# A change to a kernel

A Trainium2 kernel in raw Bass. Each change is traced through the code before it is run; then its result is given, and at the end why.

## The inputs

From the reference program:

~~~python
D_MODEL = 1024
BATCH = 1
SEQ = 256
DEPTH = 2
F32 = jnp.float32
EPS = 1e-6
MEM_LEN = 256
MAX_POS_OFFSET = 1024
SSM_WIDTH = 512
SSM_GROUP = 16
SSM_GROUPS = SSM_WIDTH // SSM_GROUP
SSM_STATE = 64
DT_MIN = 1e-3
DT_MAX = 1e-1
ATT_HEAD_DIM = 64
ATT_SLOTS = 4
DIL_PAIRS = ((128, 1), (512, 4), (2048, 16))
N_DIL = len(DIL_PAIRS)
ATT_HEADS = ATT_SLOTS * N_DIL
ATT_WIDTH = ATT_HEADS * ATT_HEAD_DIM
ATT_OUT = ATT_SLOTS * ATT_HEAD_DIM
BLOCK = 128
ROPE_THETA = 10000.0
X_HEADS = 4
X_HEAD_DIM = 128
X_WIDTH = X_HEADS * X_HEAD_DIM
N_BRANCH = 3
IN_COLS = SSM_WIDTH + 3 * ATT_WIDTH + X_WIDTH + N_BRANCH * D_MODEL
D_FF = 2816
N_EXPERTS = 8
TOP_K = 2
D_FF_EXPERT = 3584
N_DENSE = (DEPTH + 1) // 2
N_MOE = DEPTH // 2
kernel_name = 'hybrid_s5_dilated_memory_moe_block'
~~~

The reference program's inputs, by name, type and shape:

~~~text
x: float32 [1, 256, 1024]
mem: float32 [1, 256, 1024]
positions: int32 [1, 256]
norm_mix: float32 [2, 1024]
w_in: float32 [2, 1024, 6400]
ssm_a_re: float32 [2, 32, 64]
ssm_a_im: float32 [2, 32, 64]
ssm_log_dt: float32 [2, 32]
ssm_b_re: float32 [2, 32, 64, 16]
ssm_b_im: float32 [2, 32, 64, 16]
ssm_c_re: float32 [2, 32, 16, 64]
ssm_c_im: float32 [2, 32, 16, 64]
ssm_d: float32 [2, 512]
ssm_w_glu: float32 [2, 512, 1024]
w_ssm_out: float32 [2, 512, 1024]
att_q_norm: float32 [2, 64]
att_k_norm: float32 [2, 64]
w_att_out: float32 [2, 256, 1024]
norm_mem: float32 [2, 1024]
w_mem_kv: float32 [2, 1024, 1024]
mem_q_norm: float32 [2, 128]
mem_k_norm: float32 [2, 128]
w_mem_out: float32 [2, 512, 1024]
w_o: float32 [2, 1024, 1024]
norm_ffn: float32 [2, 1024]
ffn_w_gate: float32 [1, 1024, 2816]
ffn_w_up: float32 [1, 1024, 2816]
ffn_w_down: float32 [1, 2816, 1024]
moe_w_router: float32 [1, 1024, 8]
moe_w_gate: float32 [1, 8, 1024, 3584]
moe_w_up: float32 [1, 8, 1024, 3584]
moe_w_down: float32 [1, 8, 3584, 1024]
~~~

## The kernel

This version passes the check below. Parts that the changes do not touch are left out, as marked.

~~~python
import math
from contextlib import ExitStack
import numpy as np
import concourse.bass as bass
from concourse import mybir
F32 = mybir.dt.float32
F32R = mybir.dt.float32r
I32 = mybir.dt.int32
ALU = mybir.AluOpType
ACT = mybir.ActivationFunctionType
AX = mybir.AxisListType
P = 128
BANK = 512
NEG = -1e30
EPS = 1e-6
TWO_PI = 2 * math.pi
ROUND = 1.5 * 2.0 ** 23
ROUND_FINE = ROUND * 2.0 ** -14
PI_A = 6.28125
PI_B = float(np.float32(np.round((TWO_PI - PI_A) * 2 ** 22) / 2 ** 22))
PI_C = float(np.float32(TWO_PI - PI_A - PI_B))
def decoder_trunk(nc, x_in, mem_in, positions, norm_mix, w_in, a_re, a_im, log_dt, b_re, b_im,
# ... lines 23 to 25 left out
    _, SEQ, D = x_in.shape
    MEM = mem_in.shape[1]
    L = norm_mix.shape[0]
    C = SEQ // P
    KD = D // P
    COLS = w_in.shape[2]
    GROUPS, STATE = a_re.shape[1:]
    GCH = b_re.shape[3]
    SSM = GROUPS * GCH
    KS = SSM // P
    NJ = GROUPS * STATE // P
    HD = g_q.shape[1]
    SLOTS = w_att_out.shape[1] // HD
    DIL = (1, 4, 16)
    SPAN = 128
    NG = len(DIL)
    HEADS = NG * SLOTS
    AW = HEADS * HD
    XD = g_mq.shape[1]
    XW = w_mem_kv.shape[2] // 2
    XH = XW // XD
    Q0, K0, V0, MQ0, GATE0 = SSM, SSM + AW, SSM + 2 * AW, SSM + 3 * AW, SSM + 3 * AW + XW
    FF = ffn_gate.shape[2]
    NE = router.shape[2]
    FE = moe_gate.shape[3]
    assert SEQ == MEM == 2 * P and 2 * STATE == P and L == 2 and HD == 64 and XD == P
    TILE = 2048
    KT = TILE // BANK
    R = 3
    RM = 6
    H = 3
    KV_TILES, IN_FULL = 4, COLS // BANK
    MIX_TILES = KV_TILES + 2 * IN_FULL + 1 + 2 + 2 + 1 + 2 + 4
    NF = FF // 256
    FFN_TILES = 3 * NF
    NFE = FE // BANK
    MOE_TILES = 6 * NFE
# ... lines 63 to 66 left out
    def sem(name):
        if name not in sems:
            sems[name] = ctx.enter_context(nc.semaphore(name))
        return sems[name]
    def buffers(stack):
        return lambda name, shape, dt=F32: stack.enter_context(nc.sbuf_tensor(name, shape, dt))
    with ctx:
        sb = buffers(ctx)
        ps = ctx.enter_context(nc.psum_tensor("ps", [P, 8, BANK], F32))
# ... lines 76 to 79 left out
        ident = sb("ident", [P, P])
        ones = sb("ones", [P, P])
        before = sb("before", [P, P])
        ramp_i = sb("ramp_i", [P, SEQ], I32)
        ramp = sb("ramp", [P, SEQ])
# ... lines 85 to 124 left out
        first = ExitStack()
# ... lines 126 to 145 left out
        ffn = ExitStack()
        fb = buffers(ffn)
        hi = fb("hi", [P, H, TILE], F32R)
        lo = fb("lo", [P, H, TILE], F32R)
        aT_hi = fb("aT_hi", [P, BANK], F32R)
        aT_lo = fb("aT_lo", [P, BANK], F32R)
        gate_act = fb("gate_act", [P, BANK])
        act_out = fb("act_out", [P, BANK])
        dense_only = ExitStack()
        hT_hi = buffers(dense_only)("hT_hi", [P, KD, SEQ], F32R)
        hT_lo = buffers(dense_only)("hT_lo", [P, KD, SEQ], F32R)
        dense_only.close()
        xe = fb("xe", [P, KD, P])
        xe_hi = fb("xe_hi", [P, KD, P], F32R)
        xe_lo = fb("xe_lo", [P, KD, P], F32R)
        y_e = fb("y_e", [P, D])
        disp = fb("disp", [P, C, P])
        comb = fb("comb", [P, C, P])
        combT = fb("combT", [P, C * P])
        rt = fb("rt", [P, KD, NE])
        lg = fb("lg", [P, C, NE])
        cmp_ = fb("cmp", [P, 2, C, NE, NE])
        tie = fb("tie", [P, NE, NE])
        sel = fb("sel", [P, C, NE])
        gate = fb("gate", [P, C, NE])
        slot_of = fb("slot_of", [P, C, NE + 1])
        rstat = fb("rstat", [P, 8])
        most = fb("most", [P, 1], I32)
        ffn.close()
        def flat(t):
            names = "abcd"[:len(t.shape) - 1]
            return t[:].rearrange(f"p {' '.join(names)} -> p ({' '.join(names)})")
        def spread(a, axis, n):
            a = a.unsqueeze(axis)
            shape = list(a.shape)
            shape[axis] = n
            return a.to_broadcast(shape)
        def gmask(c, g):
            o = NG * P * c + g * (c + 1) * P
            return mask[:, o:o + (c + 1) * P]
        ADD_BANKS = (3, 6, 7, 2)
# ... lines 187 to 201 left out
        def blocks(w, k0, k1, n0, n1):
            return w[k0 * P:k1 * P, n0:n1].rearrange("(k p) n -> p k n", p=P)
# ... lines 204 to 218 left out
        COL_TILES = 2 + IN_FULL + 1 + 2 + 3 * 2 + 2
        def tile_uses():
            uses, col, mid = [], 0, 0
            for count, per_column in ((KV_TILES, 2), (2 * IN_FULL, 2), (1, 1), (2, 1), (2, 1), (1, 0.5), (2, 1), (4, 2)):
                for i in range(count):
                    if per_column == 2 and i % 2 == 0:
                        mid += 1
                        uses.append(("middle_tiles_used", mid))
                    else:
                        col += 2 if per_column == 0.5 else 1
                        uses.append(("columns_done", col))
            assert col == COL_TILES and len(uses) == MIX_TILES
            return uses, mid
        USES, MIDDLE = tile_uses()
        ATT_UNITS = C * SLOTS
        UNITS = ATT_UNITS + C * XH // 2
        VISIT_PARTS = (2, 1) * (NJ // 4)
        SSM_COLS = 2 + sum(VISIT_PARTS) // 2
        FILL = [(t, i) for t in range(SSM_COLS + 1, IN_FULL) for i in range(2)][1:] + [(IN_FULL, 0), ("glu", 0), ("glu", 1)]
        assert (SSM_COLS - 1) * BANK >= GATE0 and len(FILL) <= UNITS
        BATCHES = (("ssm", 1), ("b", 2), ("c", 2), ("h", KD // 2), ("u", KS // 2), ("qk", HEADS // 2), ("mem_qk", XH),
                   ("ssm_out", KS // 2), ("att_out", 1), ("mem_out", XH // 2), ("merged", KD // 2), ("ffn", KD // 2))
        def batches_to(l, name):
            n = KD // 2 + l * sum(b for _, b in BATCHES)
            for key, b in BATCHES:
                n += b
                if key == name:
                    return n
# ... lines 247 to 249 left out
        N_SMALL = 7
        BASE = [0, MIX_TILES + FFN_TILES]
# ... lines 252 to 254 left out
        def _(sp):
            def load(n, src, shift=0):
                if n >= R:
                    i = n - R if n < BASE[1] + R else n - R - BASE[1]
                    if MIX_TILES <= i and n < BASE[1] + R:
                        sp.wait_ge(sem("lo_ready"), i - MIX_TILES + 1 + R * shift)
                    else:
                        name, count = USES[i]
                        sp.wait_ge(sem(name), count + (0 if n < BASE[1] + R else {"columns_done": COL_TILES}.get(name, MIDDLE)))
                v = ring[:, n % R, :].rearrange("p (k n) -> p k n", n=src.shape[2])
                sp.dma_start(v, src).then_inc(full[n % R], 16)
# ... lines 266 to 285 left out
                    def gate_tile(w, f):
                        return w[0][:, bass.ds(f * 256, 256)].rearrange("(k p) n -> p k n", p=P)
                    def down_tile(f):
                        return ffn_down[0][bass.ds(f * 256, 256), :].rearrange("(k p) n -> p k n", p=P)
# ... lines 290 to 300 left out
            sp.wait_ge(sem("probsT_ready"), L * UNITS)
            def load_e(c, src, turn, first=False):
                if not first:
                    sp.wait_ge(sem("lo_ready"), FFN_TILES + RM * (turn - 1) + c % RM + 1)
                v = ring_e[:, c % RM, :].rearrange("p (k n) -> p k n", n=src.shape[2])
                sp.dma_start(v, src).then_inc(full_e[c % RM], 16)
            def moe_src(e, f, i):
                w = (moe_gate, moe_gate, moe_up, moe_up)[i]
                src = w[0].rearrange("e k n -> (e k) n")[
                    bass.ds(e * D + (i % 2) * KT * P, KT * P), bass.ds(f * BANK, BANK)]
                return src.rearrange("(k p) n -> p k n", p=P)
            def moe_down_src(e, f, i):
                src = moe_down[0].rearrange("e k n -> (e k) n")[
                    bass.ds(e * FE + f * BANK + i * 2 * P, 2 * P), :]
                return src.rearrange("(k p) n -> p k n", p=P)
            def expert_loads(e, turn0, first):
                for i in range(4):
                    load_e(i, moe_src(e, 0, i), turn0, first)
# ... lines 319 to 348 left out
            def chain(ins):
                n[0] += 1
                ins.then_inc(built, 1)
                pool.wait_ge(built, n[0])
# ... lines 353 to 370 left out
            def rsqrt_mean(dst, src, count, of, done):
                pool.wait_ge(*of)
                chain(nc.gpsimd.tensor_scalar(src, src, 1.0 / count, EPS, ALU.mult, ALU.add))
                nc.gpsimd.tensor_tensor(dst, src, half_neg[:, 0:src.shape[1]], ALU.pow).then_inc(done, 1)
# ... lines 375 to 388 left out
        def _(pe):
            tr = [0]
            used = [0]
            def batch(ins, wait=None):
                if wait:
                    pe.wait_ge(*wait)
                if tr[0] >= 4:
                    pe.wait_ge(sem("transposed_used"), tr[0] - 3)
                col = 0
                for a in ins:
                    o = ps[0:a.shape[1], 4 + tr[0] % 4, col:col + a.shape[0]]
                    last = nc.tensor.transpose(o, a, ident[0:a.shape[0], 0:a.shape[0]])
                    col += a.shape[0]
                tr[0] += 1
                last.then_inc(sem("transposed"), 1)
            def tile(n, width=BANK):
                pe.wait_ge(full[n % R], 16 * (n // R + 1))
                return ring[:, n % R, :].rearrange("p (k n) -> p k n", n=width)
# ... lines 407 to 422 left out
            def columns(n, tiles, lhs, k_tile, width=BANK):
                for i in range(tiles):
                    part(n, i, tiles, lhs, k_tile, width)
            def mixer(l):
# ... lines 427 to 506 left out
                def blocks_of(u):
                    return 4 if u >= ATT_UNITS else NG * (u // SLOTS + 1)
                def transpose_probs(u):
                    for b in range(blocks_of(u)):
                        nc.tensor.transpose(ps[:, 6 + b // 4, b % 4 * P:(b % 4 + 1) * P],
                                            pr[:, u % 2, b * P:(b + 1) * P], ident[:])
# ... lines 513 to 585 left out
                for k in range(0, KD, 2):
                    batch([h[:, c, (k + i) * P:(k + i + 1) * P] for i in range(2) for c in range(C)],
                          (sem("h_ready"), 2 * l + 3))
            def split_product(o, x_hi, x_lo, w_hi, w_lo, first, end):
                nc.tensor.matmul(o, x_hi, w_hi, start=first, stop=False, skip_group_check=True)
                nc.tensor.matmul(o, x_hi, w_lo, start=False, stop=False, skip_group_check=True)
                return nc.tensor.matmul(o, x_lo, w_hi, start=False, stop=end, skip_group_check=True)
            def split_tile(m, width, shift=0):
                pe.wait_ge(sem("lo_ready"), m + 1 + shift)
                return (hi[:, m % H, :].rearrange("p (k n) -> p k n", n=width),
                        lo[:, m % H, :].rearrange("p (k n) -> p k n", n=width))
            def dense():
                def hidden(bank, m, shift):
                    w_hi, w_lo = split_tile(m, 256, shift)
                    for c in range(C):
                        for k in range(KD):
                            last = split_product(ps[:, bank, c * 256:(c + 1) * 256], hT_hi[:, k, c * P:(c + 1) * P],
                                                 hT_lo[:, k, c * P:(c + 1) * P], w_hi[:, k, :], w_lo[:, k, :],
                                                 k == 0, k == KD - 1)
                    last.then_inc(sem("split_used"), 1)
                def act_transposes(f):
                    pe.wait_ge(sem("act_ready"), f)
                    for j in range(2):
                        for c in range(C):
                            last = nc.tensor.transpose(ps[:, 2, j * SEQ + c * P:j * SEQ + (c + 1) * P],
                                                       act_out[:, c * 256 + j * P:c * 256 + (j + 1) * P], ident[:])
                    last.then_inc(sem("actT_done"), 1)
                def down(f, m, shift, first, end):
                    pe.wait_ge(sem("actT_ready"), f)
                    w_hi, w_lo = split_tile(m, D, shift)
                    for c in range(C):
                        for half in range(2):
                            for j in range(2):
                                t = slice(j * SEQ + c * P, j * SEQ + (c + 1) * P)
                                last = split_product(ps[:, 4 + 2 * c + half, :], aT_hi[:, t], aT_lo[:, t],
                                                     w_hi[:, j, half * BANK:(half + 1) * BANK],
                                                     w_lo[:, j, half * BANK:(half + 1) * BANK],
                                                     first and j == 0, end and j == 1)
                    last.then_inc(sem("split_used"), 1)
                def step(f, shift, first):
                    pe.wait_ge(sem("silu_done"), f)
                    hidden(0, 2, shift)
                    act_transposes(f)
                    hidden(1, 3, shift)
                    down(f, 4, shift, first, False)
# ... lines 631 to 638 left out
            def experts():
# ... lines 640 to 651 left out
                nc.tensor.matmul(ps[:, 3, 2 * NE:3 * NE], ones[:], sel[:, 1, :], start=False,
                                 stop=True).then_inc(sem("places_done"), 1)
                def gather(count):
                    pe.wait_ge(sem("dispatch_ready"), count)
                    for k in range(KD):
                        for c in range(C):
                            last = nc.tensor.matmul(ps[:, 6 + k // 4, k % 4 * P:(k % 4 + 1) * P],
                                                    h[:, c, k * P:(k + 1) * P], disp[:, c, :],
                                                    start=c == 0, stop=c == 1, skip_group_check=True)
                    last.then_inc(sem("gathered"), 1)
                def hidden(bank, m, shift):
                    for i in range(2):
                        w_hi, w_lo = split_tile(m + i, BANK, shift)
                        for k in range(KT):
                            kk = i * KT + k
                            last = split_product(ps[:, bank, :], xe_hi[:, kk, :], xe_lo[:, kk, :], w_hi[:, k, :],
                                                 w_lo[:, k, :], kk == 0, kk == KD - 1)
                        if i == 0:
                            last.then_inc(sem("split_used"), 1)
                    last.then_inc(sem("split_used"), 1)
                def act_transposes(a):
                    pe.wait_ge(sem("act_ready"), a)
                    for j in range(4):
                        last = nc.tensor.transpose(ps[:, 2, j * P:(j + 1) * P], act_out[:, j * P:(j + 1) * P], ident[:])
                    last.then_inc(sem("actT_done"), 1)
                def down(a, m, shift, first, end):
                    pe.wait_ge(sem("actT_ready"), a)
                    for i in range(2):
                        w_hi, w_lo = split_tile(m + i, D, shift)
                        for half in range(2):
                            for j in range(2):
                                t = slice((2 * i + j) * P, (2 * i + j + 1) * P)
                                last = split_product(ps[:, 4 + half, :], aT_hi[:, t], aT_lo[:, t],
                                                     w_hi[:, j, half * BANK:(half + 1) * BANK],
                                                     w_lo[:, j, half * BANK:(half + 1) * BANK],
                                                     first and i == 0 and j == 0, end and i == 1 and j == 1)
                        if i == 0:
                            last.then_inc(sem("split_used"), 1)
                    last.then_inc(sem("split_used"), 1)
                def gate_first(e, gathers):
                    pe.wait_ge(sem("xe_ready"), gathers)
                    pe.wait_ge(sem("silu_done"), NF + NFE * e)
                    hidden(0, FFN_TILES, MOE_TILES * e)
                def expert(e, gathers, last_one):
                    a0 = NF + NFE * e
                    s0 = MOE_TILES * e
                    M = FFN_TILES
                    pe.wait_ge(sem("act_ready"), a0)
                    hidden(1, M + 2, s0)
                    pe.wait_ge(sem("added"), 4 * e + 1)
                    def step(f, shift, first):
                        pe.wait_ge(sem("silu_done"), a0 + f)
                        hidden(0, M + 4, shift)
                        act_transposes(a0 + f)
                        hidden(1, M + 6, shift)
                        down(a0 + f, M + 8, shift, first, False)
                    step(1, s0, True)
                    with pe.Fori(2, NFE) as f:
                        step(f, s0 + 6 * (f - 1), False)
                    act_transposes(a0 + NFE)
                    if not last_one:
                        gather(gathers + 1)
                    down(a0 + NFE, M + MOE_TILES - 2, s0, False, True)
                    pe.wait_ge(sem("combine_ready"), e + 1)
                    for c in range(C):
                        last = nc.tensor.transpose(ps[:, 3, c * P:(c + 1) * P], comb[:, c, :], ident[:])
                    last.then_inc(sem("combineT_done"), 1)
                    if not last_one:
                        gate_first(e + 1, gathers + 1)
                    pe.wait_ge(sem("combineT_ready"), e + 1)
                    pe.wait_ge(sem("y_ready"), e + 1)
                    pe.wait_ge(sem("actT_ready"), a0 + NFE)
                    for c in range(C):
                        for half in range(2):
                            nc.tensor.matmul(ps[:, ADD_BANKS[2 * c + half], :], combT[:, c * P:(c + 1) * P],
                                             y_e[:, half * BANK:(half + 1) * BANK], start=True,
                                             stop=True).then_inc(sem("combined"), 1)
                def one_pass(base, gathers):
                    gather(gathers + 1)
                    gate_first(base, gathers + 1)
                    with pe.Fori(0, NE - 1) as e:
                        expert(e + base, e + gathers + 1, False)
                    expert(base + NE - 1, gathers + NE, True)
                one_pass(0, 0)
                pe.wait_ge(sem("routed"), 1)
                busiest = pe.value_load(most[0:1, 0:1])
                with pe.If(busiest > P):
                    pe.wait_ge(sem("added"), 4 * NE + 1)
                    one_pass(NE, NE)
            mixer(0)
# ... lines 742 to 745 left out
        def _(act):
            emptied = [0]
            cols = [0]
            def from_batch(moves):
                act.wait_ge(sem("transposed"), emptied[0] + 1)
                for dst, src, scale in moves(ps[:, 4 + emptied[0] % 4, :]):
                    last = nc.scalar.activation(dst, src, ACT.Copy, scale=scale)
                emptied[0] += 1
                last.then_inc(sem("transposed_used"), 1)
            def pairs(dst, q, gain=None):
                def moves(b):
                    if gain is None:
                        return [(dst[:, q:q + 2, :], b.rearrange("p (k t) -> p k t", k=2), 1.0)]
                    return [(dst[:, q + i, :], b[:, i * SEQ:(i + 1) * SEQ], gain(q + i)) for i in range(2)]
                return moves
            def take_columns(dst):
                act.wait_ge(sem("columns_done"), cols[0] + 1)
                pair = 2 * (cols[0] % 2)
                last = nc.scalar.activation(dst, ps[:, pair:pair + 2, 0:dst.shape[2]], ACT.Copy)
                cols[0] += 1
                last.then_inc(sem("columns_used"), 1)
            def sum_squares(slot, src, done):
                for c in range(C):
                    last = nc.scalar.activation(junk(c), src[:, c, :], ACT.Square,
                                                accum_out=ss[:, slot + c:slot + c + 1])
                last.then_inc(sem(done), 1)
            def junk(c):
                return hT[:, 4 * c:4 * c + 4, :].rearrange("p k t -> p (k t)")
            def load_layer(l):
                s = lparams[l]
                act.dma_start(sp16[:, 0, :], a_re[l].rearrange("(j g) p -> j (g p)", g=2)).then_inc(s, 16)
                act.dma_start(sp16[:, 1, :], a_im[l].rearrange("(j g) p -> j (g p)", g=2)).then_inc(s, 16)
                act.dma_start(dt16[:], log_dt[l].rearrange("(j g) -> j g", g=2)).then_inc(s, 16)
                for r, w in enumerate((b_re, b_im)):
                    act.dma_start(b_raw[:, r], w[l].rearrange("(j g) p c -> (g p) j c", g=2)).then_inc(s, 16)
                for r, w in enumerate((c_re, c_im)):
                    for half in range(2):
                        act.dma_start(c_raw[:, r, :, half * STATE:(half + 1) * STATE],
                                       w[l].rearrange("(q g) c p -> (g c) q p", q=4)).then_inc(s, 16)
            def mixer(l):
# ... lines 786 to 820 left out
                    def moves(b):
                        v = b.rearrange("p (j g c) -> p j g c", g=2, c=GCH)
                        return [(cT[g * STATE:(g + 1) * STATE, :, r, g * GCH:(g + 1) * GCH],
                                 v[g * STATE:(g + 1) * STATE, :, g, :], 1.0 - 2.0 * r) for g in range(2)]
# ... lines 825 to 848 left out
                for s in range(UNITS + 2):
                    if 1 <= s <= UNITS:
                        w = (4 if s > ATT_UNITS else NG * ((s - 1) // SLOTS + 1)) * P
                        act.wait_ge(sem("slot_done"), (UNITS + 2) * l + s + 1)
                        nc.scalar.activation(pT[:, 0:w], flat_banks(6, 2)[:, 0:w], ACT.Copy).then_inc(
                            sem("probsT_ready"), 1)
                    if s < ATT_UNITS:
# ... lines 856 to 895 left out
                sum_squares(2, x, "x_squared")
            def flat_banks(b, n):
                return ps[:, b:b + n, :].rearrange("p b n -> p (b n)")
            def hi_part(src, src_full, m, shift, after=True):
                act.wait_ge(*src_full)
                if after:
                    act.wait_ge(sem("split_used"), m - H + 1 + shift)
                nc.scalar.activation(hi[:, m % H, :], src, ACT.Copy).then_inc(sem("hi_ready"), 1)
            def dense():
                for q in range(0, KD, 2):
                    def moves(b):
                        return [(hT_hi[:, q + i, :], b[:, i * SEQ:(i + 1) * SEQ], gains[:, 2, 0, q + i:q + i + 1])
                                for i in range(2)]
# ... lines 909 to 912 left out
                    emptied[0] += 1
                def split(m, shift, after=True):
                    n = MIX_TILES + m
                    hi_part(ring[:, n % R, :], (full[n % R], 16 * (n // R + 1 + shift)), m, 3 * shift, after)
                def silu(f, gate_done):
                    act.wait_ge(sem("split_used"), gate_done)
                    nc.scalar.activation(gate_act[:], ps[:, 0, :], ACT.Silu).then_inc(sem("silu_done"), 1)
                def act_hi(f):
                    act.wait_ge(sem("actT_done"), f)
                    nc.scalar.activation(aT_hi[:], ps[:, 2, :], ACT.Copy).then_inc(sem("aT_hi_ready"), 1)
                def step(f, s, wait_act):
                    split(2, s)
                    split(3, s)
                    if wait_act:
                        act.wait_ge(sem("split_used"), 3 * f - 1)
                    act_hi(f)
                    split(4, s)
                    act.wait_ge(sem("act_ready"), f)
                    silu(f, 3 * f)
# ... lines 932 to 940 left out
                with act.Fori(2, NF) as f:
                    step(f, f - 1, True)
                act.wait_ge(sem("split_used"), 3 * NF - 1)
                act_hi(NF)
                split(FFN_TILES - 1, 0)
            def experts():
# ... lines 947 to 952 left out
                def split(c, M, s, turn):
                    hi_part(ring_e[:, c % RM, :], (full_e[c % RM], 16 * (turn + 1)), M, s)
                def gathered_high(count):
                    act.wait_ge(sem("xe_scaled"), count)
                    nc.scalar.activation(xe_hi[:], xe[:], ACT.Copy).then_inc(sem("xe_hi_ready"), 1)
                def expert(e, gathers, last_one):
                    a0 = NF + NFE * e
                    t0 = NFE * e
                    s0 = MOE_TILES * e
                    M = FFN_TILES
                    def silu(a, gate_done):
                        act.wait_ge(sem("split_used"), gate_done)
                        act.wait_ge(sem("act_ready"), a)
                        nc.scalar.activation(gate_act[:], ps[:, 0, :], ACT.Silu).then_inc(sem("silu_done"), 1)
                    def act_hi(a, down_done):
                        act.wait_ge(sem("actT_done"), a)
                        act.wait_ge(sem("split_used"), down_done)
                        nc.scalar.activation(aT_hi[:], ps[:, 2, :], ACT.Copy).then_inc(sem("aT_hi_ready"), 1)
                    for i in range(2, 4):
                        split(i, M + i, s0, t0)
                    silu(a0, M + s0 + 2)
                    def step(f, s, turn):
                        for i in range(4):
                            split(4 + i, M + 4 + i, s, turn + (4 + i) // RM)
                        act_hi(a0 + f, M + s + 4)
                        split(8, M + 8, s, turn + 1)
                        silu(a0 + f, M + s + 6)
                        split(9, M + 9, s, turn + 1)
                    step(1, s0, t0)
                    with act.Fori(2, NFE) as f:
                        step(f, s0 + 6 * (f - 1), t0 + f - 1)
                    act_hi(a0 + NFE, M + s0 + 6 * NFE - 2)
                    for i in range(2):
                        split(4 + i, M + MOE_TILES - 2 + i, s0, t0 + NFE - 1)
                    if not last_one:
                        gathered_high(gathers + 1)
                        split(0, M, s0 + MOE_TILES, t0 + NFE)
                    act.wait_ge(sem("split_used"), M + s0 + MOE_TILES)
                    nc.scalar.activation(y_e[:], flat_banks(4, 2), ACT.Copy).then_inc(sem("y_ready"), 1)
                    if not last_one:
                        split(1, M + 1, s0 + MOE_TILES, t0 + NFE)
                def one_pass(base, gathers):
                    gathered_high(gathers + 1)
                    for i in range(2):
                        split(i, FFN_TILES + i, MOE_TILES * base, NFE * base)
                    with act.Fori(0, NE - 1) as e:
                        expert(e + base, e + gathers + 1, False)
                    expert(base + NE - 1, gathers + NE, True)
                one_pass(0, 0)
                act.wait_ge(sem("routed"), 1)
                busiest = act.value_load(most[0:1, 0:1])
                with act.If(busiest > P):
                    one_pass(NE, NE)
            mixer(0)
# ... lines 1007 to 1010 left out
        def _(dve):
            done = sem("vector_chain")
            n = [0]
            V = nc.vector
            def chain(ins):
                n[0] += 1
                ins.then_inc(done, 1)
                dve.wait_ge(done, n[0])
            def reduce_angle(r, k, a):
                chain(V.tensor_scalar(k, a, 1 / TWO_PI, ROUND, ALU.mult, ALU.add))
                chain(V.tensor_scalar(k, k, ROUND, None, ALU.subtract))
                chain(V.scalar_tensor_tensor(out=r, in0=k, scalar=-PI_A, in1=a, op0=ALU.mult, op1=ALU.add))
                chain(V.scalar_tensor_tensor(out=r, in0=k, scalar=-PI_B, in1=r, op0=ALU.mult, op1=ALU.add))
                chain(V.scalar_tensor_tensor(out=r, in0=k, scalar=-PI_C, in1=r, op0=ALU.mult, op1=ALU.add))
                chain(V.tensor_scalar(r, r, 3.1415925, -3.1415925, ALU.min, ALU.max))
                return V.scalar_tensor_tensor(out=k, in0=r, scalar=-1.0, in1=r, op0=ALU.mult, op1=ALU.max)
            def scale_rows(dst, src, r0):
                for c in range(C):
                    last = V.tensor_scalar(dst[:, c, :], src[:, c, :], rs[:, r0 + c:r0 + c + 1], None, ALU.mult)
                return last
            def setup():
                dve.wait_ge(sem("mem_rs"), 1)
                scale_rows(h, h, 0).then_inc(sem("h_ready"), 1)
# ... lines 1034 to 1115 left out
            def ssm(l):
                dve.wait_ge(sem("rotation_ready"), l + 1)
                for v in range(NJ // 2):
# ... lines 1119 to 1136 left out
                    V.tensor_tensor(wv[:, :, 0, :], wa[:, :, 0, :], wb[:, :, 1, :], ALU.subtract)
                    V.tensor_tensor(wv[:, :, 1, :], wa[:, :, 1, :], wb[:, :, 0, :], ALU.add).then_inc(
                        sem("states_ready"), 1)
                    if v % 2 == 1:
# ... lines 1141 to 1148 left out
            def attention_inputs(l):
# ... lines 1150 to 1161 left out
                chain(V.tensor_tensor(t1[:], qk, qk, ALU.mult))
                V.tensor_reduce(rqk[:], t1[:].rearrange("p c (h d) -> p c h d", d=HD), AX.X, ALU.add).then_inc(
                    sem("qk_squared"), 1)
                mq = z[:, :, MQ0:MQ0 + XW]
# ... lines 1166 to 1195 left out
                def take(u):
                    if u >= ATT_UNITS:
                        c, hd = (u - ATT_UNITS) // 2, (u - ATT_UNITS) % 2 * 2
                        chain(V.reciprocal(rm2[:, 1, c, hd:hd + 2], rm[:, 1, c, hd:hd + 2]))
                        return V.tensor_tensor(omem[:, c, hd * XD:(hd + 2) * XD].rearrange("p (h d) -> p h d", d=XD),
                                               ps[:, 5, 2 * P:BANK].rearrange("p (h d) -> p h d", d=XD),
                                               spread(rm2[:, 1, c, hd:hd + 2], 2, XD), ALU.mult)
                    c, s = u // SLOTS, u % SLOTS
                    chain(V.reciprocal(stat[:, u, 2:3], stat[:, u, 1:2]))
                    return V.tensor_scalar(oatt[:, c, s * HD:(s + 1) * HD], ps[:, 5, 2 * P:2 * P + HD],
                                           stat[:, u, 2:3], None, ALU.mult)
# ... lines 1207 to 1235 left out
            def glu(l):
                dve.wait_ge(sem("glu_gate_ready"), l + 1)
                pair = 2 * (cols[0] % 2)
                last = V.tensor_tensor(sout, ps[:, pair:pair + 2, :], sig, ALU.mult)
                last.then_inc(sem("columns_used"), 2)
                cols[0] += 2
            cols = [0]
            CT = 2 + IN_FULL + 1
# ... lines 1244 to 1274 left out
            def lo_part(src, m, shift):
                dve.wait_ge(sem("hi_ready"), m + 1 + shift)
                last = V.tensor_tensor(lo[:, m % H, :], src, hi[:, m % H, :].bitcast(F32), ALU.subtract)
                last.then_inc(sem("lo_ready"), 1)
            def act_low(a):
                dve.wait_ge(sem("aT_hi_ready"), a)
                V.tensor_tensor(aT_lo[:], ps[:, 2, :], aT_hi[:].bitcast(F32), ALU.subtract).then_inc(
                    sem("actT_ready"), 1)
            def act_product(a, up_done):
                dve.wait_ge(sem("split_used"), up_done)
                dve.wait_ge(sem("silu_done"), a)
                V.tensor_tensor(act_out[:], ps[:, 1, :], gate_act[:], ALU.mult).then_inc(sem("act_ready"), 1)
            def dense():
# ... lines 1288 to 1295 left out
                def split(m, shift):
                    n_ = MIX_TILES + m
                    lo_part(ring[:, n_ % R, :], m, 3 * shift)
                split(0, 0)
                split(1, 0)
                act_product(1, 2)
                def step(f, s):
                    split(2, s)
                    split(3, s)
                    act_low(f)
                    split(4, s)
                    act_product(f + 1, 3 * f + 1)
# ... lines 1308 to 1310 left out
                split(FFN_TILES - 1, 0)
                dve.wait_ge(sem("split_used"), FFN_TILES)
                for c in range(C):
                    last = V.tensor_tensor(x[:, c, :], ps[:, 4 + 2 * c:6 + 2 * c, :].rearrange("p b n -> p (b n)"),
# ... lines 1315 to 1317 left out
            def route():
# ... lines 1319 to 1337 left out
                chain(V.tensor_reduce(rstat[:, 0:2], lg[:], AX.X, ALU.max))
                V.tensor_tensor(lg[:], lg[:], spread(rstat[:, 0:2], 2, NE), ALU.subtract).then_inc(
                    sem("logits_ready"), 1)
                dve.wait_ge(sem("routes_exp"), 1)
# ... lines 1342 to 1352 left out
                last.then_inc(sem("routed"), 1)
                V.memset(rstat[:, 5:6], 0.0).then_inc(sem("added"), 1)
            def experts():
                route()
                def dispatch(e):
                    for c in range(C):
                        last = V.tensor_scalar(disp[:, c, :], ramp[:, 0:P], slot_of[:, c, bass.ds(e, 1)], None,
                                               ALU.is_equal)
                    last.then_inc(sem("dispatch_ready"), 1)
                def scale_gathered(count):
                    dve.wait_ge(sem("gathered"), count)
                    V.tensor_tensor(xe[:], ps[:, 6:8, :].rearrange("p b (k t) -> p (b k) t", t=P),
                                    spread(gains[:, 2, 1, :], 2, P), ALU.mult).then_inc(sem("xe_scaled"), 1)
                def gathered_low(count):
                    dve.wait_ge(sem("xe_hi_ready"), count)
                    V.tensor_tensor(xe_lo[:], xe[:], xe_hi[:].bitcast(F32), ALU.subtract).then_inc(
                        sem("xe_ready"), 1)
                def split(c, M, s):
                    lo_part(ring_e[:, c % RM, :], M, s)
                def add_rows(e):
                    dve.wait_ge(sem("added"), 4 * e + 1)
                    for c in range(C):
                        for half in range(2):
                            i = 2 * c + half
                            o = slice(half * BANK, (half + 1) * BANK)
                            dve.wait_ge(sem("combined"), 4 * e + i + 1)
                            V.tensor_tensor(x[:, c, o], ps[:, ADD_BANKS[i], :], x[:, c, o], ALU.add).then_inc(
                                sem("added"), 1)
                def expert(e_here, e, gathers, first_one, last_one):
                    a0 = NF + NFE * e
                    s0 = MOE_TILES * e
                    M = FFN_TILES
                    for i in range(2, 4):
                        split(i, M + i, s0)
                    if not first_one:
                        add_rows(e - 1)
                    dve.wait_ge(sem("gathered"), gathers)
                    if not last_one:
                        dispatch(e_here + 1)
                    if not first_one:
                        dve.wait_ge(sem("combineT_done"), e)
                    for c in range(C):
                        last = V.tensor_scalar(comb[:, c, :], ramp[:, 0:P], slot_of[:, c, bass.ds(e_here, 1)],
                                               gate[:, c, bass.ds(e_here, 1)], ALU.is_equal, ALU.mult)
                    last.then_inc(sem("combine_ready"), 1)
                    act_product(a0 + 1, M + s0 + 4)
                    def step(f, s):
                        for i in range(4):
                            split(4 + i, M + 4 + i, s)
                        act_low(a0 + f)
                        for i in range(4, 6):
                            split(4 + i, M + 4 + i, s)
                        act_product(a0 + f + 1, M + s + 8)
                    with dve.Fori(1, NFE) as f:
                        step(f, s0 + 6 * (f - 1))
                    act_low(a0 + NFE)
                    split(4, M + MOE_TILES - 2, s0)
                    if not last_one:
                        scale_gathered(gathers + 1)
                    split(5, M + MOE_TILES - 1, s0)
                    if not last_one:
                        gathered_low(gathers + 1)
                        split(0, M, s0 + MOE_TILES)
                    dve.wait_ge(sem("combineT_done"), e + 1)
                    V.tensor_copy(combT[:], ps[:, 3, 0:C * P]).then_inc(sem("combineT_ready"), 1)
                    if not last_one:
                        split(1, M + 1, s0 + MOE_TILES)
                    else:
                        add_rows(e)
                def one_pass(base, gathers):
                    dispatch(0)
                    scale_gathered(gathers + 1)
                    gathered_low(gathers + 1)
                    for i in range(2):
                        split(i, FFN_TILES + i, MOE_TILES * base)
                    expert(0, base, gathers + 1, True, False)
                    with dve.Fori(1, NE - 1) as e:
                        expert(e, e + base, e + gathers + 1, False, False)
                    expert(NE - 1, base + NE - 1, gathers + NE, False, True)
                dve.wait_ge(sem("routed"), 1)
                one_pass(0, 0)
                busiest = dve.value_load(most[0:1, 0:1])
                with dve.If(busiest > P):
                    V.tensor_scalar(slot_of[:], slot_of[:], float(P), None, ALU.subtract).then_inc(sem("slots_moved"), 1)
                    dve.wait_ge(sem("slots_moved"), 1)
                    one_pass(NE, NE)
# ... lines 1439 to 1451 left out
_INS = ['x', 'mem', 'positions', 'norm_mix', 'w_in', 'ssm_a_re', 'ssm_a_im', 'ssm_log_dt', 'ssm_b_re', 'ssm_b_im',
# ... lines 1453 to 1455 left out
def kernel(**inputs):
# ... lines 1457 to 1462 left out
    for name in _INS:
        a = _np.ascontiguousarray(inputs[name])
        arrays[f"in_{name}"] = a
        args.append(nc.dram_tensor(f"in_{name}", a.shape, _mybir.dt.from_np(a.dtype), kind="ExternalInput").ap())
    shape = inputs["x"].shape
    args.append(nc.dram_tensor("out", shape, _mybir.dt.float32, kind="ExternalOutput").ap())
# ... lines 1469 to 1472 left out
~~~

## The check

Each version is built for the chip and then run in the instruction-level simulator with its race detector on. The run must end, and the outputs must be finite and agree with the reference within bounds. A version can fail by a data race, a semaphore race, a deadlock, NaN or inf, wrong values, a read of memory that it has not written, or a refusal by the build. The simulator fills memory that was never written with NaN and refuses most reads of bytes that still belong to an earlier tile.

## Change 1, to the kernel above

~~~diff
--- before.py
+++ after.py
@@ -158,10 +158,10 @@
         xe = fb("xe", [P, KD, P])
         xe_hi = fb("xe_hi", [P, KD, P], F32R)
         xe_lo = fb("xe_lo", [P, KD, P], F32R)
-        y_e = fb("y_e", [P, D])
+        y_hi = fb("y_hi", [P, D], F32R)
+        y_lo = fb("y_lo", [P, D], F32R)
         disp = fb("disp", [P, C, P])
-        comb = fb("comb", [P, C, P])
-        combT = fb("combT", [P, C * P])
+        dispT = fb("dispT", [P, C * P], F32R)
         rt = fb("rt", [P, KD, NE])
         lg = fb("lg", [P, C, NE])
         cmp_ = fb("cmp", [P, 2, C, NE, NE])
@@ -699,33 +699,34 @@
                     pe.wait_ge(sem("act_ready"), a0)
                     hidden(1, M + 2, s0)
                     pe.wait_ge(sem("added"), 4 * e + 1)
+                    for c in range(C):
+                        last = nc.tensor.transpose(ps[:, 3, c * P:(c + 1) * P], disp[:, c, :], ident[:])
+                    last.then_inc(sem("dispatchT_done"), 1)
                     def step(f, shift, first):
                         pe.wait_ge(sem("silu_done"), a0 + f)
                         hidden(0, M + 4, shift)
                         act_transposes(a0 + f)
+                        if first and not last_one:
+                            gather(gathers + 1)
                         hidden(1, M + 6, shift)
                         down(a0 + f, M + 8, shift, first, False)
                     step(1, s0, True)
                     with pe.Fori(2, NFE) as f:
                         step(f, s0 + 6 * (f - 1), False)
                     act_transposes(a0 + NFE)
-                    if not last_one:
-                        gather(gathers + 1)
                     down(a0 + NFE, M + MOE_TILES - 2, s0, False, True)
-                    pe.wait_ge(sem("combine_ready"), e + 1)
-                    for c in range(C):
-                        last = nc.tensor.transpose(ps[:, 3, c * P:(c + 1) * P], comb[:, c, :], ident[:])
-                    last.then_inc(sem("combineT_done"), 1)
                     if not last_one:
                         gate_first(e + 1, gathers + 1)
-                    pe.wait_ge(sem("combineT_ready"), e + 1)
+                    pe.wait_ge(sem("dispatchT_ready"), e + 1)
                     pe.wait_ge(sem("y_ready"), e + 1)
-                    pe.wait_ge(sem("actT_ready"), a0 + NFE)
                     for c in range(C):
+                        t = slice(c * P, (c + 1) * P)
                         for half in range(2):
-                            nc.tensor.matmul(ps[:, ADD_BANKS[2 * c + half], :], combT[:, c * P:(c + 1) * P],
-                                             y_e[:, half * BANK:(half + 1) * BANK], start=True,
-                                             stop=True).then_inc(sem("combined"), 1)
+                            o = ps[:, ADD_BANKS[2 * c + half], :]
+                            d = slice(half * BANK, (half + 1) * BANK)
+                            nc.tensor.matmul(o, dispT[:, t], y_hi[:, d], start=True, stop=False)
+                            nc.tensor.matmul(o, dispT[:, t], y_lo[:, d], start=False, stop=True).then_inc(
+                                sem("combined"), 1)
                 def one_pass(base, gathers):
                     gather(gathers + 1)
                     gate_first(base, gathers + 1)
@@ -978,19 +979,20 @@
                         split(8, M + 8, s, turn + 1)
                         silu(a0 + f, M + s + 6)
                         split(9, M + 9, s, turn + 1)
-                    step(1, s0, t0)
-                    with act.Fori(2, NFE) as f:
+                    with act.Fori(1, NFE) as f:
                         step(f, s0 + 6 * (f - 1), t0 + f - 1)
-                    act_hi(a0 + NFE, M + s0 + 6 * NFE - 2)
-                    for i in range(2):
-                        split(4 + i, M + MOE_TILES - 2 + i, s0, t0 + NFE - 1)
+                    split(4, M + MOE_TILES - 2, s0, t0 + NFE - 1)
                     if not last_one:
+                        act.wait_ge(sem("split_used"), M + s0 + MOE_TILES - 4)
                         gathered_high(gathers + 1)
-                        split(0, M, s0 + MOE_TILES, t0 + NFE)
+                    split(5, M + MOE_TILES - 1, s0, t0 + NFE - 1)
+                    act_hi(a0 + NFE, M + s0 + MOE_TILES - 4)
+                    if not last_one:
+                        for i in range(2):
+                            split(i, M + i, s0 + MOE_TILES, t0 + NFE)
+                    act.wait_ge(sem("combined"), 4 * e + 1)
                     act.wait_ge(sem("split_used"), M + s0 + MOE_TILES)
-                    nc.scalar.activation(y_e[:], flat_banks(4, 2), ACT.Copy).then_inc(sem("y_ready"), 1)
-                    if not last_one:
-                        split(1, M + 1, s0 + MOE_TILES, t0 + NFE)
+                    nc.scalar.activation(y_hi[:], flat_banks(4, 2), ACT.Copy).then_inc(sem("y_hi_ready"), 1)
                 def one_pass(base, gathers):
                     gathered_high(gathers + 1)
                     for i in range(2):
@@ -1369,15 +1371,16 @@
                         sem("xe_ready"), 1)
                 def split(c, M, s):
                     lo_part(ring_e[:, c % RM, :], M, s)
-                def add_rows(e):
+                def add_rows(e_here, e):
                     dve.wait_ge(sem("added"), 4 * e + 1)
                     for c in range(C):
                         for half in range(2):
                             i = 2 * c + half
                             o = slice(half * BANK, (half + 1) * BANK)
                             dve.wait_ge(sem("combined"), 4 * e + i + 1)
-                            V.tensor_tensor(x[:, c, o], ps[:, ADD_BANKS[i], :], x[:, c, o], ALU.add).then_inc(
-                                sem("added"), 1)
+                            V.scalar_tensor_tensor(x[:, c, o], ps[:, ADD_BANKS[i], :],
+                                                   gate[:, c, bass.ds(e_here, 1)], x[:, c, o], ALU.mult,
+                                                   ALU.add).then_inc(sem("added"), 1)
                 def expert(e_here, e, gathers, first_one, last_one):
                     a0 = NF + NFE * e
                     s0 = MOE_TILES * e
@@ -1385,40 +1388,40 @@
                     for i in range(2, 4):
                         split(i, M + i, s0)
                     if not first_one:
-                        add_rows(e - 1)
-                    dve.wait_ge(sem("gathered"), gathers)
+                        add_rows(e_here - 1, e - 1)
+                    for i in range(4, 6):
+                        split(i, M + i, s0)
+                    act_product(a0 + 1, M + s0 + 4)
+                    dve.wait_ge(sem("dispatchT_done"), e + 1)
+                    V.tensor_copy(dispT[:], ps[:, 3, 0:C * P]).then_inc(sem("dispatchT_ready"), 1)
                     if not last_one:
+                        dve.wait_ge(sem("gathered"), gathers)
                         dispatch(e_here + 1)
-                    if not first_one:
-                        dve.wait_ge(sem("combineT_done"), e)
-                    for c in range(C):
-                        last = V.tensor_scalar(comb[:, c, :], ramp[:, 0:P], slot_of[:, c, bass.ds(e_here, 1)],
-                                               gate[:, c, bass.ds(e_here, 1)], ALU.is_equal, ALU.mult)
-                    last.then_inc(sem("combine_ready"), 1)
-                    act_product(a0 + 1, M + s0 + 4)
-                    def step(f, s):
-                        for i in range(4):
+                    def step(f, s, first=False):
+                        for i in range(2 if first else 0, 4):
                             split(4 + i, M + 4 + i, s)
                         act_low(a0 + f)
-                        for i in range(4, 6):
-                            split(4 + i, M + 4 + i, s)
+                        split(8, M + 8, s)
+                        if first and not last_one:
+                            scale_gathered(gathers + 1)
+                        split(9, M + 9, s)
                         act_product(a0 + f + 1, M + s + 8)
-                    with dve.Fori(1, NFE) as f:
+                    step(1, s0, True)
+                    with dve.Fori(2, NFE) as f:
                         step(f, s0 + 6 * (f - 1))
-                    act_low(a0 + NFE)
                     split(4, M + MOE_TILES - 2, s0)
                     if not last_one:
-                        scale_gathered(gathers + 1)
+                        gathered_low(gathers + 1)
                     split(5, M + MOE_TILES - 1, s0)
+                    act_low(a0 + NFE)
                     if not last_one:
-                        gathered_low(gathers + 1)
-                        split(0, M, s0 + MOE_TILES)
-                    dve.wait_ge(sem("combineT_done"), e + 1)
-                    V.tensor_copy(combT[:], ps[:, 3, 0:C * P]).then_inc(sem("combineT_ready"), 1)
-                    if not last_one:
-                        split(1, M + 1, s0 + MOE_TILES)
-                    else:
-                        add_rows(e)
+                        for i in range(2):
+                            split(i, M + i, s0 + MOE_TILES)
+                    dve.wait_ge(sem("y_hi_ready"), e + 1)
+                    V.tensor_tensor(y_lo[:], ps[:, 4:6, :].rearrange("p b n -> p (b n)"), y_hi[:].bitcast(F32),
+                                    ALU.subtract).then_inc(sem("y_ready"), 1)
+                    if last_one:
+                        add_rows(e_here, e)
                 def one_pass(base, gathers):
                     dispatch(0)
                     scale_gathered(gathers + 1)
~~~

### Trace

1. The hunks in order.
   - Buffers: `y_e` becomes `y_hi` and `y_lo` (F32R). `comb` and `combT` go, and `dispT` (F32R, [P, 256]) comes.
   - PE `expert`: `disp` is transposed into bank 3 (`dispatchT_done`). The next gather (banks 6 and 7) moves into step 1. The `comb` transposes and three waits go. The combine becomes two matmuls per bank of `ADD_BANKS` = (3, 6, 7, 2).
   - ACT `expert`: step 1 joins the `Fori`. The tail is reordered, `act_hi` gets a new count, and `y_hi` waits on `combined` and signals `y_hi_ready`.
   - DVE `add_rows`: it takes `e_here` and multiplies by `gate`.
   - DVE `expert`: it copies `dispT`, dispatches and scales early, and writes `y_lo` (`y_ready`).

2. Constants: NF = 2816/256 = 11, FFN_TILES = M = 33, NFE = 3584/512 = 7, MOE_TILES = 42, H = 3, RM = 6. For expert 0, a0 = 11 and s0 = 0. Tiles 0 and 1 are gate and 2 and 3 are up. Step f uses 6f-2 and 6f-1 for gate, 6f and 6f+1 for up, 6f+2 and 6f+3 for down. The last down uses 40 and 41.

3. Space per partition: `y_e` of 4096 bytes becomes 8192, `comb` and `combT` free 2048, and `dispT` takes 1024. The net growth is 3072 bytes. The full total cannot be formed, since lines 63 to 66 and 85 to 145 are partly left out. A small refusal risk remains.

4. Operand legality. `dispT` is written by `V.tensor_copy` into F32R, and `y_hi` by ACT into F32R, as `xe_lo` and `xe_hi` are. The combine pairs F32R with F32R. `V.scalar_tensor_tensor` in `add_rows` has one PSUM tensor input, `ps[:, ADD_BANKS[i], :]`, a [P, 1] `gate` scalar and SBUF `x`; all start at partition 0. The Trainium skill's PSUM page allows VectorE one PSUM tensor input. These forms close.

5. Is bank 3 free for the `disp` transposes? PE first waits `added` >= 4*e+1. DVE seeds `added` with the memset in `route`, and each `add_rows` adds four. At e = 0 the value 1 is the seed; at e = 3 the value 13 means three experts have been added. Bank 3 has then been read, and `disp` was complete, because the preceding gather waited `dispatch_ready`.

6. Can `dispatch(e_here + 1)` overwrite `disp` too early? DVE first waits `dispatchT_done` >= e+1, after the transposes, and `gathered` >= gathers, after the current gather. Both readers are covered. For e = 0, gathers is 1 and both waits have producers already issued. The last expert does no dispatch.

7. Does the early gather hang? PE reaches it after `act_transposes(a0 + 1)`, which waits `act_ready` 12 - 1 + 1 = a0+1 = 12. DVE produces that in `act_product(12, M+4)`. Before it DVE splits tiles 4 and 5, whose high parts need `split_used` M+2 and M+3: tiles 0 to 2, all issued by PE before the waits concerned. DVE then waits `dispatchT_done` >= 1, which PE issues right after `hidden(1, M+2)`. The copy follows, then dispatch, so `dispatch_ready` 2 arrives and the gather runs.

8. DVE in step 1 splits 6 and 7, does `act_low(12)`, splits 8, then `scale_gathered(2)`. ACT's tile 8 high part needs `split_used` M+6, met by `hidden(0, M+4)` before the gather. Tile 9 needs M+7, met by tile 6, after the gather. No cycle closes here. The old contents of `xe` were last read for `xe_hi` and `xe_lo`: `gathered_low` had waited `xe_hi_ready`, so overwriting `xe` is ordered after ACT's read, and DVE's own read signals `xe_ready`, which PE awaits in `gate_first` ahead of the `split_used` count that DVE's `act_product` waits for.

9. Middle trip f = 4: ACT's `act_hi(15, M+22)` follows PE's transposes of step 4; tiles 20 and 21, step 3's down, are below the count 22. ACT's first trip now runs inside the loop with s = s0 and turn = t0, the same values as the removed direct call.

10. Does the lower `act_hi` count race? The final call waits `split_used` M+38, while step 6's down uses tiles 38 and 39 and reads `aT_hi`. The old count was M+40. But `act_hi` also waits `actT_done` >= 18, signalled by the transposes that PE issues after that down. The Trainium skill's TensorE page states that matmuls start and complete in program order, so the down has finished. This closes.

11. `gathered_high(gathers + 1)` overwrites `xe_hi` after `split_used` M+38, which includes tiles 36 and 37, the last readers of `xe_hi`. `xe_lo` follows through `xe_hi_ready`. Splits 40 and 41 lead PE into the last down, and splits of the next expert's tiles 0 and 1 feed `gate_first`. These need `split_used` M+40 and M+41: for tile 0, m-H+1+shift = 33-2+42 = 73 = M+40, and for tile 1, 74 = M+41. Both come from the last down.

12. Tail of expert 0. ACT executes
   `act.wait_ge(sem("combined"), 4 * e + 1)`, which is `combined` >= 1, and only then writes `y_hi` with `.then_inc(sem("y_hi_ready"), 1)`.
   Who raises `combined`? PE, in the new combine, on the second matmul of each bank: four per expert. Which value stands before expert 0's combine?

13. The reader fixes the numbering: `add_rows` waits `combined` >= `4 * e + i + 1` before reading bank i of expert e. For e = 0 and i = 0 that is 1, the first combine matmul of expert 0. A seed of 1 would let this read pass before its matmul, so `combined` starts this phase at 0. Unlike `added`, no seed of it is printed; parts of `experts` and `route` are left out, but a seed would contradict this count.

14. Follow the wait back. PE raises `combined` to 1 only after `pe.wait_ge(sem("y_ready"), e + 1)`, that is `y_ready` >= 1. `y_ready` is raised only by DVE's `y_lo` subtraction, placed after `dve.wait_ge(sem("y_hi_ready"), e + 1)`, that is >= 1. `y_hi_ready` is raised only by ACT's copy behind `combined` >= 1. The cycle is ACT on PE, PE on DVE, DVE on ACT.

15. Could another expert break it? At e = 0 no earlier expert has raised `combined`. At e = 1 the wait would be 5 while one earlier expert supplies only 4, so the same circle stands. Timing cannot help, since each engine takes its instructions in order and no other printed line raises any of the three semaphores.

16. Remaining place: `y_hi` and `y_lo` read banks 4 and 5 in turn, ACT then DVE, ordered by `y_hi_ready`, and PE's next write there follows `y_ready`. No earlier race turned up before this point.

17. Weighing: the cycle at the end of expert 0 is certain on every schedule, and nothing traced before it fails. The unseen space total is the only earlier doubt. The forecast is that the run stops in a deadlock, with ACT waiting for the combine that its own copy must feed.

Verdict before the run: it deadlocks (chance of passing: 3 in 100).

### Result

The version deadlocked.

~~~text
DeadlockException: Deadlock detected!
simulate(): machine quiescent with 22 timeline(s) still parked — deadlock:
  Core 0: ACT waits for PE, PE waits for DVE, DVE waits for ACT.
  The program has branches, so an instruction said to be still to come may never run.
  Core 0: ACT is stuck at I-5004 (RegisterAlu, just before kernel.py:995): combined (Sem170) is 0 a
~~~

## Trying a fix

Step 14 found this cycle. The message's ACT, PE, DVE ring and `combined` at 0 fit expert 0's wait for 1; the message is cut before the count. Only earlier combines must free `y_hi`, so the wait needs `4 * e`, as the following expert's `4 * e + 1` would also fail.

~~~diff
--- before.py
+++ after.py
@@ -991,5 +991,5 @@
                         for i in range(2):
                             split(i, M + i, s0 + MOE_TILES, t0 + NFE)
-                    act.wait_ge(sem("combined"), 4 * e + 1)
+                    act.wait_ge(sem("combined"), 4 * e)
                     act.wait_ge(sem("split_used"), M + s0 + MOE_TILES)
                     nc.scalar.activation(y_hi[:], flat_banks(4, 2), ACT.Copy).then_inc(sem("y_hi_ready"), 1)
~~~

Expert 0 now waits for 0 and starts the chain; expert e waits for all four banks of expert e-1, whose matmuls read `y_hi` and `y_lo`. PE raises the next count only after `y_ready`, so no semaphore race follows. Space is unchanged. Later experts and the conditional second pass run for the first time, but their printed bank reuse and counts close. A fault hidden by the deadlock is the main remaining risk. Chance of passing: 92 in 100.

The patched version passed the check.

The pass confirms that a wait for `4 * e` ends the cycle; it does not show chip behaviour, as the patched version was not run on a chip. The patch cures the fault and gives up nothing. "the conditional second pass run for the first time" is unproven: that pass needs `busiest > P`. "the wait needs `4 * e`" overstates: the following `split_used` wait already covers the earlier combine, so by the printed code dropping the line would be another mend; that was not run.

## Why change 1 failed

The rule comes from the code: each engine runs its stream in order, so a wait whose increment lies behind that same wait never ends. Before the change, ACT's `y_e` copy waited for `split_used` from the expert's last down, which PE issues after the previous combine; that order protected the buffer without any wait on `combined`.

A chip would hang too, by the code's own waits; the debugging page of the Trainium skill names unsatisfiable semaphore waits as a cause of kernel hangs.

The trace in hindsight. The forecast was right. Steps 12 to 14 decided it.

Step 11 is false in "Both come from the last down". `split_used` counts M+40 after tiles 0 to 39, so the next expert's tile 0 is released by tile 39, in step 6's down; only M+41 comes from the last down, tile 40.

Step 13 inferred that `combined` starts at 0 with parts of `experts` and `route` left out; the message confirms it. Step 3's doubt about space is settled: the build accepted the version and the simulator ran it. The trace named no second fault, and the patched version passed with one count changed.

To carry over. When a change makes a producer wait for an earlier round's consumers, evaluate the wait for the first round and for a later one: either its semaphore already stands at that count, or the increments still missing must not lie behind the producer's own signal.
